# A change to a kernel

A Trainium2 kernel in raw Bass. Each change is traced through the code before it is run; then its result is given, and at the end why.

## The inputs

From the reference program:

~~~python
D_MODEL = 1024
BATCH = 1
SEQ = 512
DEPTH = 1
HEAD_DIM = 64
A_HEADS = 8
DIL_PATTERNS = ((128, 1), (512, 4), (2048, 16))
DIL_BLOCK = 128
B_HEADS = 8
B_KV_HEADS = 2
B_GROUP = B_HEADS // B_KV_HEADS
CMP_LEN = 32
CMP_STRIDE = 16
CMP_HIDDEN = 128
SEL_BLOCK = 64
SEL_TOPN = 16
SEL_Q_CHUNK = 64
CMP_OVERLAP = (1.0, 2.0, 2.0, 2.0, 1.0)
WIN_LEN = 512
WIN_BLOCK = 128
N_BRANCH = 3
REL_BUCKETS = 32
REL_MAX_DIST = 2048
N_HEADS_TOTAL = A_HEADS + B_HEADS
FFN_HIDDEN = ((-(-8 * D_MODEL // 3)) + 255) // 256 * 256
RMS_EPS = 1e-6
A_WIDTH = A_HEADS * HEAD_DIM
B_WIDTH = B_HEADS * HEAD_DIM
KV_WIDTH = B_KV_HEADS * HEAD_DIM
GATE_WIDTH = B_HEADS * N_BRANCH
IN_SPLITS = (A_WIDTH, A_WIDTH, A_WIDTH, B_WIDTH, KV_WIDTH, KV_WIDTH, KV_WIDTH, KV_WIDTH, KV_WIDTH, KV_WIDTH, GATE_WIDTH)
IN_WIDTH = sum(IN_SPLITS)
SCALE = HEAD_DIM ** -0.5
DEPTH_2 = 2
GRID_W = 64
CTX_LEN = 256
AXIS_DIM = HEAD_DIM // 2
ROPE_THETA = 10000.0
EPS = 1e-6
Q_BLOCK = 128
N_MOD = 6
GLA_HEADS = 4
def setup_inputs(seed=0):
    out = dict(first_inputs(seed))
    for name, value in second_inputs(seed + 1).items():
        if name != "x":
            out[name + "_2"] = value
    return out
def setup_inputs(seed=0):
    import zlib
    import numpy as np
    out = dict(_drawn_inputs(seed))
    spreads = {}
    factors = {'norm1_g': 4.904,
     'rel_bias': 3.523,
     'cmp_k_b1': 8.0,
     'cmp_v_b1': 5.941,
     'norm2_g': 3.127,
     'norm_mix_2': 5.705,
     'norm_ffn_2': 3.452,
     'gla_gate_b_2': 4.685,
     'gla_out_norm_2': 8.0,
     'att_q_norm_2': 8.0,
     'att_k_norm_2': 8.0,
     'swa_sink_2': 8.0,
     'swa_q_norm_2': 8.0,
     'swa_k_norm_2': 8.0,
     'router_group_b_2': 7.654,
     'router_expert_b_2': 7.583}
    for name, (base, spread) in spreads.items():
        noise = np.random.default_rng([zlib.crc32(name.encode()), seed]).standard_normal(out[name].shape)
        drawn = base * np.exp(spread * noise) if base else spread * noise
        out[name] = jnp.asarray(drawn.astype(out[name].dtype))
    for name, factor in factors.items():
        out[name] = (out[name] * factor).astype(out[name].dtype)
    return out
~~~

## The kernel

This version passes the check below. Parts that the changes do not touch are left out, as marked.

~~~python
from contextlib import ExitStack
import itertools
import numpy as np
import concourse.bass as bass
from concourse import mybir
F32 = mybir.dt.float32
U8, U32, I32 = mybir.dt.uint8, mybir.dt.uint32, mybir.dt.int32
ALU = mybir.AluOpType
ACT = mybir.ActivationFunctionType
AXX = mybir.AxisListType.X
P = 128
D = 1024
DK = D // P
SEQ, CTX = 512, 256
ST, CT = SEQ // P, CTX // P
NT = ST + CT
# ... lines 17 to 21 left out
AQ, AK, AV, BQ = 0, 512, 1024, 1536
# ... lines 23 to 36 left out
PLACES = 4
# ... lines 38 to 69 left out
    full = np.stack([np.stack([co, co], 2), np.stack([-si, si], 2)], 1).reshape(SEQ, 2, HD)
# ... lines 71 to 88 left out
    def __init__(self, sem):
        self.sem, self.total = sem, 0
    def reserve(self, n):
        base = self.total
        self.total += n
        return base
class Chain:
    def __init__(self, eng, sem):
        self.eng, self.sem, self.n = eng, sem, 0
# ... lines 98 to 104 left out
    def __init__(self, k, owners, first=0, count=8, lane=0, turn=0):
        self.k, self.owners, self.first, self.count, self.turn = k, owners, first, count, turn
        self.full_sem, self.taken_sems = k.lanes[lane]
        self.full = self.full_sem.reserve(len(owners))
        self.base = {e: self.taken_sems[e].reserve(sum(o == e for o in owners)) for e in ("act", "dve")}
    def bank(self, u):
        return self.k.ps[:, (self.first + (u + self.turn) % self.count) % 8, :]
    def may_fill(self, pe, u):
        if u >= self.count:
            self.taken(pe, u - self.count)
    def taken(self, eng, v):
        o = self.owners[v]
        eng.wait_ge(self.taken_sems[o].sem, self.base[o] + self.owners[:v + 1].count(o))
    def filled(self, ins):
        ins.then_inc(self.full_sem.sem, 1)
    def await_full(self, eng, u):
        eng.wait_ge(self.full_sem.sem, self.full + u + 1)
    def take(self, u, ins):
        ins.then_inc(self.taken_sems[self.owners[u]].sem, 1)
# ... lines 124 to 126 left out
    def __init__(self, k):
        self.k = k
# ... lines 129 to 137 left out
    def __init__(self, k, *parts):
        super().__init__(k)
        self.parts = parts
# ... lines 141 to 152 left out
def alternate(n):
    return ["act" if i % 2 else "dve" for i in range(n)]
class Ring:
    def __init__(self, k):
        self.k, self.loads, self.next = k, [], 0
        self.landed_at, self.count = [], [0] * SLOTS
        self.early, self.behind = set(), {}
# ... lines 160 to 165 left out
    def slot(self, n):
        return self.k.ring[:, n % SLOTS, :]
    def await_landed(self, pe, n):
        pe.wait_ge(self.k.landed[n % SLOTS], self.landed_at[n])
# ... lines 170 to 173 left out
        for n, parts in enumerate(self.loads):
# ... lines 175 to 187 left out
        for place, src in self.loads[n]:
# ... lines 189 to 201 left out
    def __init__(self, k, lhs, nk, w, width, tiles, take, owners=None, rows=P, norm=None):
        super().__init__(k)
        self.lhs, self.tiles, self.take_fn, self.nk, self.rows = lhs, tiles, take, nk, rows
        self.blocks = []
# ... lines 206 to 210 left out
        self.banks = Banks(k, owners or alternate(n))
        done = lambda eng, i: self.banks.taken(eng, n - len(tiles) + i)
        self.norm = norm(done) if callable(norm) else norm and TileNorm(k, norm, done, 0 if n == 8 else 4, inside=True)
        self.stores = callable(norm)
        self.begun, self.between, self.after = 0, None, None
# ... lines 216 to 220 left out
        c0, cn, slots = self.blocks[0]
# ... lines 222 to 229 left out
        for c0, cn, slots in self.blocks[:-1] if self.norm else self.blocks:
# ... lines 231 to 258 left out
        c0, cn, slots = self.blocks[-1]
# ... lines 260 to 275 left out
        for c0, cn, _ in self.blocks:
# ... lines 277 to 299 left out
    PARTS = *((p, j) for p in ("P1", "P5", "P6", "P4", "P7", "P2") for j in range(3)), ("P3", 0), ("P3", 1)
# ... lines 301 to 309 left out
        self.b11, self.b12, self.b22, self.b21 = quarter(0, 0), quarter(0, 1), quarter(1, 1), quarter(1, 0)
# ... lines 311 to 315 left out
        self.made, self.added = k.sums_made.reserve(len(self.SUMS)), k.partials_added.reserve(len(self.ADDS))
        self.full = k.parts_full.reserve(len(self.PARTS))
        self.norm = norm(self.tile_done)
# ... lines 319 to 321 left out
    def after_sum(self, eng, name):
        eng.wait_ge(self.k.sums_made.sem, self.made + self.SUMS.index(name) + 1)
    def after_add(self, eng, name):
        eng.wait_ge(self.k.partials_added.sem, self.added + self.ADDS.index(name) + 1)
    def after_part(self, eng, name):
        eng.wait_ge(self.k.parts_full.sem, self.full + self.PARTS.index(name) + 1)
# ... lines 328 to 338 left out
    def part(self, pe, name, rows, weights, j, who, used=0):
# ... lines 340 to 349 left out
        k, both = self.k, (0, 1)
# ... lines 351 to 354 left out
            self.part(pe, "P1", high1, self.loaded(self.b11, j), j, both).then_inc(k.parts_full.sem, 1)
        self.after_sum(pe, ("T1", 2))
        for j in range(3):
            self.part(pe, "P5", self.extra, self.blended(j), j, both, 0 if j else 9).then_inc(k.parts_full.sem, 1)
# ... lines 359 to 363 left out
            self.part(pe, "P6", high1, self.blended(j), j, both, 1 if j == 2 else 0).then_inc(k.parts_full.sem, 1)
        for j in range(3):
            self.after_sum(pe, ("T4", min(j + 1, 2)))
            self.part(pe, "P4", low2, self.blended(j), j, both, 1 if j < 2 else 0).then_inc(k.parts_full.sem, 1)
# ... lines 368 to 370 left out
            self.part(pe, "P7", low1, self.blended(j), j, both, (5, 1, 0)[j]).then_inc(k.parts_full.sem, 1)
# ... lines 372 to 374 left out
            self.part(pe, "P2", high2, self.loaded(self.b21_again, j), j, both).then_inc(k.parts_full.sem, 1)
# ... lines 376 to 457 left out
class OutBySeven(Stage):
# ... lines 459 to 461 left out
    PARTS = tuple((p, i) for p in ("P1", "P2", "P3", "P6", "P5", "P7", "P4") for i in range(2))
# ... lines 463 to 469 left out
        self.b11, self.b22 = quarter(0, 0), quarter(1, 1)
        self.t2 = k.rg.pass_over(2)
        self.t1 = self.t2 + 1
        self.b12, self.b21 = quarter(0, 1), quarter(1, 0)
        self.s1, self.s2, self.s4, self.s3 = [k.T[:, at:at + 1024].rearrange("p (c n) -> p c n", c=4) for at in (6144, 7168, 8192, 10240)]
        self.made, self.added = k.sums_made.reserve(len(self.SUMS)), k.partials_added.reserve(len(self.ADDS))
        self.full = k.parts_full.reserve(len(self.PARTS))
        self.norm = TileNorm(k, norm, self.tile_done, 0, inside=True)
        self.between, self.after = None, None
    def after_sum(self, eng, name):
        eng.wait_ge(self.k.sums_made.sem, self.made + self.SUMS.index(name) + 1)
    def after_add(self, eng, *name):
        eng.wait_ge(self.k.partials_added.sem, self.added + self.ADDS.index(name) + 1)
    def after_part(self, eng, *name):
        eng.wait_ge(self.k.parts_full.sem, self.full + self.PARTS.index(name) + 1)
# ... lines 485 to 488 left out
    def part(self, pe, name, i, rows, weights, used=0):
# ... lines 490 to 500 left out
        k, rg = self.k, self.k.rg
# ... lines 502 to 531 left out
    def vector(self, dve, ch):
        k, rg = self.k, self.k.rg
        low1, low2, high1, high2 = self.quadrant(0, 0), self.quadrant(1, 0), self.quadrant(0, 1), self.quadrant(1, 1)
        b11, b12, b21, b22, t1, t2 = (rg.slot(n) for n in (self.b11, self.b12, self.b21, self.b22, self.t1, self.t2))
        def made(out, a, b, op=ALU.subtract):
# ... lines 537 to 582 left out
def copy(eng, name, out, src, scale=None):
    if name == "act":
        return eng.activation(out, src, ACT.Copy, scale=1.0 if scale is None else scale)
    if scale is None:
        return eng.tensor_copy(out, src)
    return eng.tensor_scalar(out, src, scale, None, ALU.mult)
class Norm(Stage):
    def __init__(self, k, sets, banks=8):
        super().__init__(k)
        self.sets = sets
        self.tiles = [t for ts, _, _ in sets for t in ts]
        self.units = [(i, c) for i in range(len(sets)) for c in range(DK)]
        self.banks = Banks(k, alternate(len(self.units)), 0, banks)
        self.sq = k.norm_squares.reserve(len(self.tiles))
        self.rt = k.norm_roots.reserve(1)
        self.hn = k.norm_rows.reserve(len(self.tiles))
    def scalar(self, act, ch):
# ... lines 600 to 604 left out
        t0, t1 = self.tiles[0], self.tiles[-1] + 1
        act.activation(k.ss2[:, t0:t1], k.ss2[:, t0:t1], ACT.Sqrt).then_inc(k.norm_roots.sem, 1)
        self._take(act, "act")
    def vector(self, dve, ch):
        k = self.k
        t0, t1 = self.tiles[0], self.tiles[-1] + 1
# ... lines 611 to 644 left out
def norm_stage(k, sets, banks=8):
# ... lines 646 to 648 left out
class TileNorm(Stage):
    def __init__(self, k, sets, ready, first, hn=None, inside=False):
# ... lines 651 to 654 left out
        self.pairs = [t for ts, _, _ in sets for t in ts[::2]]
        self.behind = {2 * p + 2: [p] for p in range(len(self.pairs) - 1)} if inside else {}
        self.rest = range(len(self.pairs) - 1 if inside else 0, len(self.pairs))
        self.units = [(i, t, c) for i, x in enumerate(sets) for t in x[0][::2] for c in range(0, DK, 2)]
        self.banks = Banks(k, alternate(len(self.units)), first, 4, lane=2)
# ... lines 660 to 686 left out
    def pair_taken(self, pe, p):
        self.banks.taken(pe, 4 * p + 2)
        self.banks.taken(pe, 4 * p + 3)
# ... lines 690 to 699 left out
    def take(self, eng, name, p):
        k = self.k
        for u in range(4 * p, 4 * p + 4):
# ... lines 703 to 705 left out
            _, gain, shift = self.sets[i]
# ... lines 707 to 718 left out
    def __init__(self, k, sets, ready, first):
        Stage.__init__(self, k)
        self.ready, self.hn = ready, k.HN
        self.tiles = [t for ts, _, _ in sets for t in ts]
        self.scales = [(gain, shift) for ts, gain, shift in sets for _ in ts]
        n = len(self.tiles)
        self.banks = Banks(k, alternate(2 * n), first, 4, lane=2)
        self.squares, self.roots, self.rows = k.norm_squares.reserve(n), k.norm_roots.reserve(n), k.norm_rows.reserve(n)
# ... lines 727 to 750 left out
    def taken(self, pe, i):
        self.banks.taken(pe, 2 * i)
        self.banks.taken(pe, 2 * i + 1)
class RowAndTileNorm:
    def __init__(self, k, sets, gain, hn, done, ctx_landed, away, late):
        self.k, self.gain, self.hn, self.done, self.away, self.late = k, gain, hn, done, away, late
        self.squares, self.roots, self.rows = k.row_squares.reserve(ST), k.row_roots.reserve(ST), k.row_normed.reserve(ST)
        self.stored, self.stored_last = k.small_landed.reserve(16 * (ST + len(late))), k.last_row_stored.reserve(16)
        def ready(eng, i):
            if i < 2:
                eng.wait_ge(ctx_landed[0].sem, ctx_landed[1])
            else:
                eng.wait_ge(k.row_normed.sem, self.rows + i - 1)
        self.norm = TileNorm(k, sets, ready, 0, hn, inside=True)
        self.behind, self.pairs = {1: [0], 2: [1]}, self.norm.pairs
        self.ctx_landed = ctx_landed
# ... lines 767 to 794 left out
    def take(self, eng, name, p):
        self.norm.take(eng, name, p)
# ... lines 797 to 812 left out
    def rows_stored(self, eng):
        eng.wait_ge(self.k.small_landed.sem, self.stored + 16 * (ST + len(self.late)))
        eng.wait_ge(self.k.last_row_stored.sem, self.stored_last + 16)
class Transposes(Stage):
    def __init__(self, k, units):
        super().__init__(k)
        self.units = units
        self.banks = Banks(k, alternate(len(units)))
    def tensor(self, pe):
        for u, (src, rows, tiles, dst, scale) in enumerate(self.units):
# ... lines 823 to 827 left out
        for u, (src, rows, tiles, dst, scale) in enumerate(self.units):
# ... lines 829 to 836 left out
class PairAttention(Stage):
    def __init__(self, k, packs, width, probs, off_t, sbufs, tbanks, recips, loads=None, side=None, before=0):
        super().__init__(k)
        self.before, self.then = before, None
# ... lines 841 to 843 left out
        self.units = [(pi, ui, u) for pi, pk in enumerate(packs) for ui, u in enumerate(pk["units"])]
# ... lines 845 to 847 left out
        owners, self.chunks, self.rb = [], [[] for _ in self.units], {}
# ... lines 849 to 880 left out
        self.add = k.packs_added.reserve(sum(not pk["first"] for pk in packs))
# ... lines 882 to 899 left out
    def score_pieces(self, u, h):
        at, out = 0, []
        for kT, kn, q in u["keys"]:
            done = 0
            while done < kn:
                place = at + (h * self.width if self.wide else 512 * h)
# ... lines 906 to 1050 left out
    def vector(self, dve, ch):
# ... lines 1052 to 1055 left out
        for i in range(N + 4):
# ... lines 1057 to 1112 left out
            if pi is not None:
# ... lines 1114 to 1127 left out
                if pi:
                    self.t.await_full(dve, self.rb[pi - 1])
# ... lines 1130 to 1135 left out
                dve.tensor_copy(wide, rd3.unsqueeze(3).to_broadcast(shape)).then_inc(k.recips_done.sem, 1)
# ... lines 1137 to 1163 left out
    for _ in range(n):
        pe.matmul(k.ps[:, bank, 0:P], k.ident[:, :], k.ident[:, :], start=True, stop=True)
class Load(Stage):
    def __init__(self, k, pairs):
        super().__init__(k)
        self.pairs = pairs
        self.base = k.small_landed.reserve(16 * len(pairs))
    def gpsimd(self, pool, ch):
        for dst, src in self.pairs:
            pool.dma_start(dst, src).then_inc(self.k.small_landed.sem, 16)
        pool.wait_ge(self.k.small_landed.sem, self.base + 16 * len(self.pairs))
class ModStart(Stage):
    def __init__(self, k):
        super().__init__(k)
        self.clear = k.step_done.reserve(1)
# ... lines 1179 to 1191 left out
class ModSums:
    ROUNDS = [(l, r) for l in range(2) for r in range(3)]
    HOOKS = 20
    def __init__(self, k, A, dram, bank, slots, acc, biases):
        self.k, self.A, self.dram, self.bank, self.slots, self.acc, self.biases = k, A, dram, bank, slots, acc, biases
        n = len(self.ROUNDS)
        self.last = [next(h for h in range(self.HOOKS) if 16 * i + 15 in self.steps(h)) for i in range(n)]
        self.landed = [k.mod_landed[s].reserve(16 * len(range(s, n * DK, len(slots)))) for s in range(len(slots))]
        self.bias, self.used = k.mod_bias_landed.reserve(64 * n), k.mods_used.reserve(n * DK)
        self.full, self.added = k.mods_full.reserve(n), k.mods_added.reserve(n)
        self.turned, self.taken = k.mods_turned.reserve(n), k.mods_taken.reserve(n)
        self.stored = k.mods_stored.reserve(16 * 16)
# ... lines 1204 to 1245 left out
    def vector(self, dve, ch, h):
        k = self.k
        for s in self.steps(h):
# ... lines 1249 to 1258 left out
            else:
                ins = dve.scalar_tensor_tensor(acc, w, by, acc, ALU.mult, ALU.add)
# ... lines 1261 to 1264 left out
        for i, last in enumerate(self.last):
            l, r = self.ROUNDS[i]
            if h == last + 1:
                dve.wait_ge(k.mods_full.sem, self.full + i + 1)
                dve.wait_ge(k.mod_bias_landed.sem, self.bias + 64 * (i + 1))
                if self.stores_before(i):
                    dve.wait_ge(k.mods_stored.sem, self.stored + self.stores_before(i))
                halves = lambda x: x.rearrange("p (a n) -> p a n", a=2)
                dve.tensor_tensor(halves(k.modrow[:, :]), halves(k.ps[:, self.bank, :]), self.biases[i % 2],
                                  ALU.add).then_inc(k.mods_added.sem, 1)
            if h == last + 2:
                dve.wait_ge(k.mods_turned.sem, self.turned + i + 1)
# ... lines 1277 to 1294 left out
    def scalar_end(self, act):
        act.wait_ge(self.k.mods_stored.sem, self.stored + 16 * 16)
class Start(Stage):
    def __init__(self, k, x, sets, pairs):
        super().__init__(k)
        self.x, self.pairs = x, pairs
        self.small = k.small_landed.reserve(16 * len(pairs))
        self.set_eps = k.step_done.reserve(1)
        def ready(eng, i):
            if i == 0:
                eng.wait_ge(k.step_done.sem, self.set_eps + 1)
            eng.wait_ge(k.x_landed_in[i], 16)
        self.norm = TileNorm(k, sets, ready, 0)
    def small_landed(self, eng):
        eng.wait_ge(self.k.small_landed.sem, self.small + 16 * len(self.pairs))
    def gpsimd(self, pool, ch):
        for dst, src in self.pairs:
            pool.dma_start(dst, src).then_inc(self.k.small_landed.sem, 16)
    def scalar(self, act, ch):
        k = self.k
        for t in range(ST):
            act.dma_start(k.X[:, t, :], self.x[t * P:(t + 1) * P, :]).then_inc(k.x_landed_in[t], 16)
# ... lines 1317 to 1333 left out
    def turned(self, eng):
        self.norm.banks.taken(eng, 6)
        self.norm.banks.taken(eng, 7)
class BiasRows(Stage):
    def __init__(self, k, table, hot, buf):
        super().__init__(k)
        self.table, self.hot, self.buf = table, hot, buf
        self.banks = Banks(k, ["dve"] * 4, 4, 4, lane=2)
        self.units = [(s, c0, min(512, ROW - c0)) for s in range(2) for c0 in (0, 512)]
    def tensor(self, pe):
        for u, (s, c0, cn) in enumerate(self.units):
            self.banks.may_fill(pe, u)
            self.banks.filled(pe.matmul(self.banks.bank(u)[0:8, 0:cn], self.table[:, 8 * s:8 * s + 8],
                                        self.hot[:, s, c0:c0 + cn], start=True, stop=True))
    def vector(self, dve, ch):
        for u, (s, c0, cn) in enumerate(self.units):
            self.banks.await_full(dve, u)
            self.banks.take(u, dve.tensor_copy(self.buf[:, s, c0:c0 + cn], self.banks.bank(u)[0:8, 0:cn]))
class BiasSpread(Stage):
    def __init__(self, k, buf, dram, spread, rows):
# ... lines 1354 to 1363 stand in the diff
    def __init__(self, k, A, kraw, vraw):
        super().__init__(k)
        self.raw, self.slots, self.w1 = [kraw, vraw], [], [A["cmp_k_w1"][0], A["cmp_v_w1"][0]]
        self.blk_ready = k.step_done.reserve(2)
        self.hid_full = k.psum_full.reserve(2)
        self.hid_done = k.gates_done.reserve(2)
        self.kc_full = k.psum_full.reserve(2)
        self.blk = [k.cmpblk(i) for i in range(2)]
        self.hid = k.cmphid
# ... lines 1373 to 1377 left out
    def products(self, pe, i, half):
# ... lines 1379 to 1382 left out
        k.rg.await_landed(pe, n)
# ... lines 1384 to 1402 left out
    def blocks(self, dve):
# ... lines 1404 to 1410 left out
    def taken(self, dve):
        k = self.k
        dve.wait_ge(k.psum_full.sem, self.kc_full + 1)
        dve.tensor_copy(k.kcmp[:, :], k.ps[:, 4, 0:NCMP])
        dve.wait_ge(k.psum_full.sem, self.kc_full + 2)
        dve.tensor_copy(k.vcmp[0:NCMP, :], k.ps[0:NCMP, 5, 0:2 * HD])
    def gelu(self, act, i):
        k = self.k
        act.wait_ge(k.psum_full.sem, self.hid_full + i + 1)
        for g in range(2):
            act.activation(self.hid[:, i, g * NCMP:(g + 1) * NCMP], k.ps[:, 4 + 2 * i + g, 0:NCMP],
                           ACT.Gelu_apprx_tanh, bias=k.b1[:, i:i + 1])
# ... lines 1423 to 1431 stand in the diff
            self.slots.append((cn, [plan_columns(k, w, k0, 4, c0, cn) for k0 in (0, 4)]))
            for kind, at, n, dst, scale in items:
# ... lines 1434 to 1447 stand in the diff
        for u, (b, kind, at, n, t, _, _) in enumerate(self.units):
            cn, slots = self.slots[b]
# ... lines 1450 to 1464 stand in the diff
            if b in self.INSIDE and i % 2 == 0:
                self.compress.products(pe, self.INSIDE.index(b), i // 2)
            if b == self.END and i == 0:
                self.compress.tensor(pe)
            if u == self.last_of(b):
                pe.drain().then_inc(k.weights_used, 4 if b in self.INSIDE else 2)
# ... lines 1471 to 1483 stand in the diff
            if u == len(self.units) - 1:
                preload(act, k, ACT.Exp)
            self._take(act, "act", u)
            if u == self.last_of(self.READY) + 2:
                act.wait_ge(k.step_done.sem, self.compress.blk_ready + 2)
                act.activation(k.gate3[:, :, :], k.Zb(IN_W)[:, :, GL:GL + 24], ACT.Sigmoid).then_inc(k.step_done.sem, 1)
            if x[0] in self.INSIDE and u == self.last_of(x[0]):
                self.compress.gelu(act, self.INSIDE.index(x[0]))
    def vector(self, dve, ch):
        k = self.k
        for u, x in enumerate(self.units):
# ... lines 1495 to 1500 stand in the diff
                self.banks.taken(dve, 1)
                self.compress.blocks(dve)
            if u == self.last_of(self.READY) + 3:
                dve.tensor_scalar(k.sink[:, :], k.sink[:, :], -1.0, None, ALU.mult)
# ... lines 1505 to 1507 left out
                dve.tensor_tensor(g, g, k.cmpvalid[:, :].unsqueeze(2).to_broadcast((P, ST, 8)), ALU.mult)
# ... lines 1509 to 1511 left out
    def __init__(self, k, zw, parts, tmp, rope):
        super().__init__(k)
        self.zw, self.parts, self.tmp, self.rope = zw, parts, tmp, rope
        self.asked = k.norm_mean.reserve(len(parts))
        self.got = k.norm_roots.reserve(len(parts))
# ... lines 1517 to 1574 left out
class EvenIn(Stage):
    ORDER = ([4, 5, 0, 1, 2, 3], [5, 4, 3, 2, 1, 0])
# ... lines 1577 to 1632 left out
    def rank(self, pe):
        k = self.k
        k.rg.await_landed(pe, self.rank_slot)
# ... lines 1636 to 1649 left out
    def begin(self, pe, norm, projection):
# ... lines 1651 to 1654 left out
        self.k.rg.await_landed(pe, self.rank_slot)
# ... lines 1656 to 1658 left out
        for s in self.qk_slots:
            self.k.rg.await_landed(pe, s)
        self.column_part(pe, 0, 2, c0, cn)
    def column_block(self, pe, p):
        k = self.k
        for s in self.qk_slots:
            k.rg.await_landed(pe, s)
# ... lines 1666 to 1685 left out
    def units(self, pe, n):
        k = self.k
        for x in range(self.unit, self.unit + n):
            b, t = x // NT, x % NT
            c0, cn, slots = self.blocks[b]
            if t == 0:
                for s in slots:
                    k.rg.await_landed(pe, s)
# ... lines 1694 to 1748 left out
    def output(self, pe, t):
# ... lines 1750 to 1753 left out
        before = [self.ORDER[d].index(t) for d in range(2)]
# ... lines 1755 to 1781 left out
    def head_copies(self, act, which):
        for i in which:
            src, dst, ts, scale = self.pairs[i]
# ... lines 1785 to 1845 left out
    def copies(self, act, n):
        z = self.k.Zb(EV_W)
        for x in range(self.copied, self.copied + n):
            b, t = x // NT, x % NT
            c0, cn, _ = self.blocks[b]
# ... lines 1851 to 1919 left out
    def score_copies(self, dve, lv):
        k = self.k
        for v in range(NT):
# ... lines 1923 to 1926 left out
            if lv < 0:
                eye = k.ident[:, :].unsqueeze(1).to_broadcast((P, 4, P))
                ins = dve.scalar_tensor_tensor(acc, ps, 2.0, eye, ALU.mult, ALU.mult)
# ... lines 1930 to 1948 left out
    def state_sums(self, dve, ch, i):
        k = self.k
        for d in range(2):
# ... lines 1952 to 1957 left out
            for p in range(2):
                ins = dve.scalar_tensor_tensor(k.gS[:, d, i, p, :], k.gS[:, d, i - 1, p, :], k.gdecay[:, d, p * NT + t:p * NT + t + 1],
# ... lines 1960 to 1997 left out
    def __init__(self, k, pairs):
        super().__init__(k)
        self.pairs = pairs
        self.base = k.gate_rows.reserve(16 * len(pairs))
# ... lines 2002 to 2006 left out
class RowStores(Stage):
# ... lines 2008 to 2022 left out
    def place(self, i):
        return self.k.Z[:, 5120 + D * i:5120 + D * (i + 1)]
# ... lines 2025 to 2054 left out
class Router(Stage):
    def __init__(self, k, l, tiles, stores, rows_gate):
        super().__init__(k)
        self.l, self.tiles, self.stores, self.rows_gate = l, tiles, stores, rows_gate
        self.lots = [(0, len(tiles) - 2), (len(tiles) - 2, len(tiles))]
        self.banks = Banks(k, ["act", "dve", "dve"], 0 if len(tiles) == NT else 4, 4)
        self.e = k.step_done.reserve(4)
        self.gate = k.small_landed.reserve(16 * len(rows_gate))
        self.freed = k.places_free.reserve(1)
# ... lines 2064 to 2106 left out
    def vector(self, dve, ch):
# ... lines 2108 to 2166 left out
        spread = lambda x: x.unsqueeze(2).to_broadcast((P, n, 4, 4))
# ... lines 2168 to 2177 left out
class Dispatch(Stage):
    def __init__(self, k, n, router):
        super().__init__(k)
        self.n, self.m, self.router = n, quads_bound(n * P), router
        self.banks = Banks(k, ["dve"] * 5)
        self.hot = k.step_done.reserve(3)
        self.ready = k.lists_ready.reserve(1)
        self.tokens = k.tokens_ready.reserve(1)
        self.gathers = None
# ... lines 2187 to 2207 left out
    def vector(self, dve, ch):
# ... lines 2209 to 2246 left out
        pairs = lambda x: x.rearrange("p (a n) m -> p a n m", a=2)
# ... lines 2248 to 2270 left out
    def __init__(self, k, l, A, router, dispatch, gu_full, y_full, y_stored, back, late_back, gates):
        self.k, self.w, self.m, self.gu_full, self.y_full, self.y_stored = k, A["experts"][l], dispatch.m, gu_full, y_full, y_stored
        self.n0 = k.rg.lend(self)
        self.router, self.freed, self.lists = router, router.freed, dispatch.ready
        self.raised = [t.sem for t in k.gu_landed + k.down_landed if t.reserve(1 if l == 0 else 0) == 0]
        self.gu_landed = [t.reserve(32 * len(range(a, NEXP, PLACES))) for a, t in enumerate(k.gu_landed)]
        self.down_landed = [t.reserve(16 * len(range(a, NEXP, DOWNS))) for a, t in enumerate(k.down_landed)]
        self.back, self.late_back, self.gates = back, late_back, gates
        self.tiles_back, self.late_tiles_back = k.tiles_back.reserve(16 * len(back)), k.late_tiles_back.reserve(16 * len(late_back))
        self.gates_landed = k.gates_landed.reserve(16 * len(gates))
        self.early = []
# ... lines 2282 to 2349 left out
class Experts(Stage):
# ... lines 2351 to 2375 left out
    def tensor(self, pe):
# ... lines 2377 to 2421 left out
        e, before = w.expert_of(pe, 0), None
        for t in range(m):
# ... lines 2424 to 2438 left out
            before, e = e, after
# ... lines 2440 to 2596 left out
    def __init__(self, k, tiles, y, out, back):
        super().__init__(k)
        self.back, back.combine = back, self
        self.tiles, self.y, self.out = tiles, y, out
        n = len(tiles)
        self.stored = k.out_stored.reserve(16 * n)
        self.landed = [k.token_landed[i].reserve(32) for i in range(n)]
        self.done = k.both_done.reserve(n)
# ... lines 2605 to 2632 left out
class CombineProject(Stage):
# ... lines 2634 to 2775 left out
    def place(self, u):
        if u < 2 * ST:
            return u // 2, OQ + 512 * (u % 2), 512, 8, 8 * u
        t = u - 2 * ST
        return t, OK_, 256, 2, 8 * 2 * ST + 2 * t
    def copy_unit(self, act, u):
        t, c0, cn, _, _ = self.place(u)
        self.banks.await_full(act, u)
        self.banks.take(u, act.activation(self.k.Zb(OD_W)[:, t, c0:c0 + cn], self.banks.bank(u)[:, 0:cn], ACT.Copy))
    def head_roots(self, act, u):
        k = self.k
        t, c0, _, heads, at = self.place(u)
# ... lines 2788 to 2855 left out
    def head_norm(self, dve, ch, u):
        k = self.k
        t, c0, _, heads, at = self.place(u)
# ... lines 2859 to 2879 left out
class GatedTurned(Stage):
# ... lines 2881 to 2894 left out
    def unit(self, pe, u, columns):
        k, s, half, which = self.k, self.slots[u // 4], u // 2 % 2, u % 2
# ... lines 2897 to 2900 left out
    def begin(self, pe, u, norm=None):
        if norm:
            norm.pair_taken(pe, 0)
        for s in self.slots[0]:
            self.k.rg.await_landed(pe, s)
        self.unit(pe, u, slice(0, self.n // 2))
        self.begun.add(u)
    def tensor(self, pe):
        k = self.k
        for u in range(2 * self.chunks):
            s, half, which = self.slots[u // 4], u // 2 % 2, u % 2
            if u % 4 == 0:
                k.rg.await_landed(pe, s[0])
                k.rg.await_landed(pe, s[1])
# ... lines 2915 to 2922 left out
    def scalar(self, act, ch):
        k = self.k
        for i in range(self.chunks):
            self.gu.await_full(act, 2 * i)
# ... lines 2927 to 2931 left out
    def vector(self, dve, ch):
        k = self.k
        for i in range(self.chunks):
            self.gu.await_full(dve, 2 * i + 1)
# ... lines 2936 to 2939 left out
def two_blocks(nc, A, C, out, scratch):
    ctx = ExitStack()
    with ctx:
# ... lines 2943 to 2947 left out
        def tally(name):
            return Tally(sem(name))
# ... lines 2950 to 2996 left out
        T = k.T
        k.rT, k.rC = T[:, 10240:11008], T[:, 11008:11008 + NT * 16].rearrange("p (t e) -> p t e", e=16)
        k.HN = T[:, 0:NT * D].rearrange("p (t n) -> p t n", n=D)
        qkT = T[:, 0:14 * SEQ].rearrange("p (b n) -> p b n", n=SEQ)
# ... lines 3001 to 3091 left out
        k.row_mods_landed, k.row_gains_ready, k.tokens_ready = tally("row_mods_landed"), tally("row_gains_ready"), tally("row_tokens_ready")
        k.moe_sems = {n: tally("moe_" + n) for n in ("x_transposed", "x_out_act", "x_out_dve", "gu_half", "gu_full", "silu_ready", "hid_ready",
                                                     "hid_transposed", "hid_out", "y_full", "y_out_act", "y_out_dve")}
        k.x_landed, k.second_landed = tally("rows_landed"), tally("second_rows_landed")
        k.token_landed = [tally(f"token_rows_landed_{i}") for i in range(NT)]
        k.y_stored = tally("y_stored")
        k.out_stored = tally("out_stored")
# ... lines 3099 to 3104 stand in the diff
        k.mod_landed = [tally(f"mod_weights_landed_{i}") for i in range(3)]
        k.mod_bias_landed, k.mods_used = tally("mod_bias_landed"), tally("mods_used")
        k.mods_full, k.mods_added, k.mods_turned, k.mods_taken, k.mods_stored = (
            tally("mods_" + n) for n in ("full", "added", "turned", "taken", "stored"))
        k.lanes = [(tally(f"psum_full_{i}"), {"act": tally(f"psum_taken_by_scalar_{i}"), "dve": tally(f"psum_taken_by_vector_{i}")})
# ... lines 3110 to 3120 left out
        pairs = [(k.cmpmask[:, :, :], C["cmpmask"]), (k.cmpvalid[:, :], C["cmpvalid"]),
# ... lines 3122 to 3132 left out
        bias_rows = T[0:8, 8192:8192 + 2 * ROW].rearrange("p (a n) -> p a n", a=2)
# ... lines 3134 to 3140 left out
        def to_z(w, off=0):
            z = k.Zb(w)
            return lambda eng, name, ch, t, c0, cn, ps: copy(eng, name, z[:, t, off + c0:off + c0 + cn], ps)
        def cols(z, c, n=P):
            return lambda t: z[:, t, c:c + n]
        def head_pair(z, c0, r):
            return cols(z, c0 + r * P)
        scale = HD ** -0.5
        begin, rows_of_bias = Start(k, A["x"][0], [(seq, gain(0), None)], first), BiasRows(k, table, hot, bias_rows)
# ... lines 3150 to 3166 stand in the diff
                           ap=[[ROW - 1, P], [1, 512]])
        def causal(q, kk, vcol, q0):
            units = []
            for low, high in ((0, 3), (1, 2)):
                at, n = (low + 1) * P, (low + high + 2) * P
                units.append(dict(cmp=False, n=n, tiles=[(low, 0, at), (high, at, n - at)],
                                  keys=[(lambda h: qkT[64 * h:64 * h + 64, kk, :], (i + 1) * P,
# ... lines 3174 to 3269 left out
        pairs = []
# ... lines 3271 to 3327 left out
        def _(sp):
            k.rg.fill(sp)
        @block.tensor
        def _(pe):
# ... lines 3332 to 3335 left out
        def _(dve):
# ... lines 3337 to 3341 left out
        def _(act):
# ... lines 3343 to 3347 left out
        def _(pool):
# ... lines 3349 to 3390 left out
def build(nc, inputs):
    arrays, A, C = {}, {}, {}
    for dst, src, tag in ((A, lay_out(inputs), "in"), (C, shape_constants(), "const")):
        for n, v in src.items():
            arrays[f"{tag}_{n}"] = v
            dst[n] = nc.dram_tensor(f"{tag}_{n}", v.shape, mybir.dt.from_np(v.dtype), kind="ExternalInput").ap()
    out = nc.dram_tensor("out_x", (1, SEQ, D), F32, kind="ExternalOutput").ap()
    scratch = {"bias": nc.dram_tensor("bias_rows", (16, ROW), F32, kind="Internal").ap(),
               "spread": nc.dram_tensor("bias_spread", (16, P, ROW), F32, kind="Internal").ap(),
               "h": [nc.dram_tensor(f"moe_rows_{l}", (n * P, D), F32, kind="Internal").ap() for l, n in enumerate((NT, ST))],
               "y": [nc.dram_tensor(f"moe_out_{l}", (quads_bound(n * P), P, D), F32, kind="Internal").ap()
                     for l, n in enumerate((NT, ST))],
               "away": nc.dram_tensor("rows_away", (NT * P, D), F32, kind="Internal").ap(),
               "mods": nc.dram_tensor("mod_rows", (2, 2, 6144), F32, kind="Internal").ap()}
    stages = two_blocks(nc, A, C, out, scratch)
    return arrays, stages
def kernel(**inputs):
# ... lines 3408 to 3410 left out
    arrays, _ = build(nc, inputs)
    r = run_bass_kernel_spmd(nc, [arrays], core_ids=[0])
    return r.results[0]["out_x"]
~~~

## The check

Each version is built for the chip and then run in the instruction-level simulator with its race detector on. The run must end, and the outputs must be finite and agree with the reference within bounds. A version can fail by a data race, a semaphore race, a deadlock, NaN or inf, wrong values, a read of memory that it has not written, or a refusal by the build. The simulator fills memory that was never written with NaN and refuses most reads of bytes that still belong to an earlier tile.

## Change 1, to the kernel above

~~~diff
--- before.py
+++ after.py
@@ -1354,10 +1354,12 @@
         super().__init__(k)
         self.buf, self.dram, self.spread, self.rows = buf, dram, spread, rows
         self.stored = k.small_landed.reserve(16)
+    def rows_stored(self, eng):
+        eng.wait_ge(self.k.small_landed.sem, self.stored + 16)
     def gpsimd(self, pool, ch):
         self.rows.banks.taken(pool, 3)
         pool.dma_start(self.dram.rearrange("(a h) n -> h a n", a=2), self.buf).then_inc(self.k.small_landed.sem, 16)
-        pool.wait_ge(self.k.small_landed.sem, self.stored + 16)
+        self.rows_stored(pool)
         rows = bass.AP(tensor=self.dram.tensor, offset=self.dram.offset, ap=[[ROW, 16], [0, P], [1, ROW]])
         pool.dma_start(self.spread, rows).then_inc(self.k.bias_spread, 16)
 class Compress(Stage):
@@ -1423,9 +1425,15 @@
         act.drain().then_inc(k.gates_done.sem, 1)
 class InProjection(Stage):
     READY, INSIDE, END = 2, (3, 4), 5
-    def __init__(self, k, w, blocks, load, compress, start, bias_rows):
+    PARTS = "P1", "P2", "P3", "P6", "P5", "P7", "P4"
+    PLACES = {"P1": (0, 0), "P2": (1, 0), "P3": (1, 256), "P4": (2, 0), "P5": (2, 256), "P6": (3, 0), "P7": (3, 256)}
+    DONE = "U2", "U43", "row1", "row2"
+    def __init__(self, k, w, blocks, load, compress, start, bias_rows, tokens, weights, joined, rows_stored):
         super().__init__(k)
         self.slots, self.units, self.load, self.compress = [], [], load, compress
+        self.t1, self.t2, self.t3, self.t4 = tokens
+        self.s1, self.s2, self.s4, self.s3 = [weights[:, 512 * i:512 * i + 512].rearrange("p (c n) -> p c n", c=4) for i in range(4)]
+        self.joined, self.rows_stored = joined, rows_stored
         self.start, self.bias_rows = start, bias_rows
         for b, items in enumerate(blocks):
             c0, cn = items[0][1], sum(x[2] for x in items)
@@ -1434,14 +1442,108 @@
                 self.units += [(b, kind, at - c0, n, t, dst, scale) for t in (range(ST) if kind == "rows" else [0])]
             if b in self.INSIDE:
                 self.compress.plan(self.INSIDE.index(b))
-        owners = ["act" if dst is None else x for x, (*_, dst, _) in zip(alternate(len(self.units)), self.units)]
-        self.banks = Banks(k, owners, 0, 4, lane=1)
+        self.plain = {u: i for i, u in enumerate(u for u, x in enumerate(self.units) if x[1] != "pair")}
+        self.pairs = [u for u, x in enumerate(self.units) if x[1] == "pair"][::2]
+        takers = alternate(len(self.units))
+        self.banks = Banks(k, ["act" if self.units[u][5] is None else takers[u] for u in self.plain], 0, 4, lane=1)
+        n = len(self.pairs)
+        self.full, self.done = k.pair_full.reserve(7 * n), k.pair_done.reserve(4 * n)
+        self.copied, self.made, self.turned_sums = k.pair_copied.reserve(n), k.pair_sums.reserve(4 * n), k.token_sums.reserve(4)
         self.gated = k.step_done.reserve(1)
         self.early = None
     def gpsimd(self, pool, ch):
         self.early.prefetch(pool)
     def last_of(self, b):
         return max(u for u, x in enumerate(self.units) if x[0] == b)
+    def after_part(self, eng, p, name):
+        eng.wait_ge(self.k.pair_full.sem, self.full + 7 * p + self.PARTS.index(name) + 1)
+    def after_done(self, eng, p, name):
+        eng.wait_ge(self.k.pair_done.sem, self.done + 4 * p + self.DONE.index(name) + 1)
+    def after_copy(self, eng, p):
+        eng.wait_ge(self.k.pair_copied.sem, self.copied + p + 1)
+    def after_sum(self, eng, p, i):
+        eng.wait_ge(self.k.pair_sums.sem, self.made + 4 * p + i)
+    def place(self, name):
+        bank, at = self.PLACES[name]
+        return self.k.ps[:, bank, at:at + 256]
+    def weights_of(self, p):
+        b, _, at = self.units[self.pairs[p]][:3]
+        cn, slots = self.slots[b]
+        halves = [self.k.rg.slot(n)[:, 0:4 * cn].rearrange("p (c n) -> p c n", c=4) for n in slots]
+        return [[w[:, :, at + P * i:at + P * i + P] for w in halves] for i in range(2)]
+    def bank_free(self, pe, u, p, name):
+        bank = self.PLACES[name][0]
+        before = u - 1 - (self.pairs[p] < u)
+        if before in self.plain:
+            self.banks.taken(pe, self.plain[before] - 3 + bank)
+        elif bank == 0:
+            self.after_copy(pe, p - 1)
+        else:
+            self.after_done(pe, p - 1, {1: "row1", 2: "row2", 3: "U43"}[bank])
+    def parts(self, pe, u, p, names):
+        k, h = self.k, self.k.HT
+        (a11, a12), (a21, a22) = self.weights_of(p)
+        operands = {"P1": (a11, h[:, 0:4, 0:256]), "P2": (a12, h[:, 4:8, 0:256]), "P3": (self.s4, h[:, 4:8, 256:512]), "P4": (a22, self.t4),
+                    "P5": (self.s1, self.t1), "P6": (self.s2, self.t2), "P7": (self.s3, self.t3)}
+        for name in names:
+            if name in ("P1", "P2", "P6", "P5"):
+                self.bank_free(pe, u, p, name)
+            if name == "P3":
+                self.after_sum(pe, p, 3)
+            if name == "P7":
+                self.after_sum(pe, p, 4)
+            if p == 0 and name == "P6":
+                pe.wait_ge(k.token_sums.sem, self.turned_sums + 4)
+            w, x = operands[name]
+            for c in range(4):
+                tokens = x[:, c // 2, c % 2, :] if name in ("P4", "P7") else x[:, c, :]
+                last = pe.matmul(self.place(name), w[:, c, :], tokens, start=(c == 0), stop=(c == 3))
+            last.then_inc(k.pair_full.sem, 1)
+    def token_sums(self, dve):
+        k, h = self.k, self.k.HT
+        for p in range(2):
+            self.start.norm.pair_taken(dve, p)
+        b11, b12, b21, b22 = h[:, 0:4, 0:256], h[:, 0:4, 256:512], h[:, 4:8, 0:256], h[:, 4:8, 256:512]
+        two = lambda x: x.rearrange("p (t c) n -> p t c n", t=2)
+        for i, (out, a, b) in enumerate(((self.t1, b12, b11), (self.t2, b22, self.t1), (self.t3, two(b22), two(b12)),
+                                         (self.t4, two(b21), two(self.t2)))):
+            if i:
+                dve.wait_ge(k.token_sums.sem, self.turned_sums + i)
+            dve.tensor_tensor(out, a, b, ALU.subtract).then_inc(k.token_sums.sem, 1)
+    def weight_sums(self, dve, p, which):
+        k = self.k
+        if p == len(self.pairs):
+            return
+        (a11, a12), (a21, a22) = self.weights_of(p)
+        for n in self.slots[self.units[self.pairs[p]][0]][1]:
+            k.rg.await_landed(dve, n)
+        for i in which:
+            out, a, b, op = ((self.s1, a21, a22, ALU.add), (self.s2, self.s1, a11, ALU.subtract),
+                             (self.s4, a12, self.s2, ALU.subtract), (self.s3, a11, a21, ALU.subtract))[i]
+            if i:
+                self.after_sum(dve, p, i)
+            dve.tensor_tensor(out, a, b, op).then_inc(k.pair_sums.sem, 1)
+    def join(self, dve, p, name):
+        k, j = self.k, self.joined
+        u = self.pairs[p]
+        scale = self.units[u][6] or 1.0
+        two = lambda x: x.rearrange("p (a n) -> p a n", a=2)
+        bcast = lambda x: x.unsqueeze(1).to_broadcast((P, 2, 256))
+        if name == "U2":
+            self.after_part(dve, p, "P6")
+            self.after_copy(dve, p)
+            out, x, y = j[:, 768:1024], self.place("P6"), j[:, 0:256]
+        elif name == "U43":
+            self.after_part(dve, p, "P7")
+            self.after_done(dve, p, "U2")
+            out, x, y = two(j[:, 256:768]), k.ps[:, 2:4, 256:512], bcast(j[:, 768:1024])
+        elif name == "row1":
+            self.after_done(dve, p, "U43")
+            out, x, y = self.units[u][5], k.ps[:, 1, :], j[:, 0:512]
+        else:
+            self.after_part(dve, p, "P4")
+            out, x, y = two(self.units[u + 1][5]), two(k.ps[:, 2, :]), bcast(j[:, 512:768])
+        dve.scalar_tensor_tensor(out, x, scale, y, ALU.mult, ALU.add).then_inc(k.pair_done.sem, 1)
     def tensor(self, pe):
         k = self.k
         self.start.turned(pe)
@@ -1450,15 +1552,26 @@
             if u == 0 or self.units[u - 1][0] != b:
                 for s in slots:
                     k.rg.await_landed(pe, s)
-            self.banks.may_fill(pe, u)
-            for c in range(DK):
-                w = k.rg.slot(slots[c // 4])[:, 0:4 * cn].rearrange("p (c n) -> p c n", c=4)[:, c % 4, at:at + n]
-                if kind == "turned":
-                    last = pe.matmul(self.banks.bank(u), w, k.HT[:, c, 0:SEQ], start=(c == 0), stop=(c == DK - 1))
-                else:
-                    last = pe.matmul(self.banks.bank(u)[:, 0:n], k.HT[:, c, t * P:(t + 1) * P], w,
-                                     start=(c == 0), stop=(c == DK - 1))
-            self.banks.filled(last)
+            if kind == "pair":
+                p = sum(x <= u for x in self.pairs) - 1
+                self.parts(pe, u, p, self.PARTS[4:] if u > self.pairs[p] else self.PARTS[:4])
+            else:
+                f = self.plain[u]
+                self.banks.may_fill(pe, f)
+                if u >= 4 and self.units[u - 1 - f % 4][1] == "pair":
+                    p = sum(x <= u for x in self.pairs) - 1
+                    if f % 4:
+                        self.after_done(pe, p, {1: "row1", 2: "row2", 3: "U43"}[f % 4])
+                    else:
+                        self.after_copy(pe, p)
+                for c in range(DK):
+                    w = k.rg.slot(slots[c // 4])[:, 0:4 * cn].rearrange("p (c n) -> p c n", c=4)[:, c % 4, at:at + n]
+                    if kind == "turned":
+                        last = pe.matmul(self.banks.bank(f), w, k.HT[:, c, 0:SEQ], start=(c == 0), stop=(c == DK - 1))
+                    else:
+                        last = pe.matmul(self.banks.bank(f)[:, 0:n], k.HT[:, c, t * P:(t + 1) * P], w,
+                                         start=(c == 0), stop=(c == DK - 1))
+                self.banks.filled(last)
             if u == 0:
                 self.bias_rows.tensor(pe)
             i = u - self.last_of(b) + 3
@@ -1471,13 +1584,39 @@
     def _take(self, eng, name, u):
         z = self.k.Zb(IN_W)
         b, kind, at, n, t, dst, scale = self.units[u]
-        if self.banks.owners[u] != name:
+        if kind == "pair":
+            p = sum(x <= u for x in self.pairs) - 1
+            if name == "act" and u in self.pairs:
+                self.after_sum(eng, p, 1)
+                if p:
+                    self.after_done(eng, p - 1, "row1")
+                self.after_part(eng, p, "P1")
+                eng.activation(self.joined[:, 0:256], self.place("P1"), ACT.Copy, scale=scale or 1.0).then_inc(self.k.pair_copied.sem, 1)
+            elif name == "dve" and u in self.pairs:
+                self.join(eng, p, "U2")
+            elif name == "dve":
+                nearby = u + 1 in self.pairs
+                self.join(eng, p, "U43")
+                self.join(eng, p, "row1")
+                if nearby:
+                    self.weight_sums(eng, p + 1, (0, 1, 2))
+                self.join(eng, p, "row2")
+                if nearby:
+                    self.weight_sums(eng, p + 1, (3,))
             return
-        self.banks.await_full(eng, u)
-        if kind == "turned":
-            self.banks.take(u, copy(eng, name, dst, self.banks.bank(u), scale))
-        else:
-            self.banks.take(u, copy(eng, name, z[:, t, scale:scale + n], self.banks.bank(u)[:, 0:n]))
+        f = self.plain[u]
+        if self.banks.owners[f] == name:
+            self.banks.await_full(eng, f)
+            if kind == "turned":
+                self.banks.take(f, copy(eng, name, dst, self.banks.bank(f), scale))
+            else:
+                self.banks.take(f, copy(eng, name, z[:, t, scale:scale + n], self.banks.bank(f)[:, 0:n]))
+        if name == "dve" and u + 2 in self.pairs:
+            if u + 2 == self.pairs[0]:
+                self.rows_stored(eng)
+            else:
+                self.after_part(eng, sum(x <= u for x in self.pairs) - 1, "P4")
+            self.weight_sums(eng, sum(x <= u for x in self.pairs), range(4))
     def scalar(self, act, ch):
         k = self.k
         for u, x in enumerate(self.units):
@@ -1495,6 +1634,7 @@
             self._take(dve, "dve", u)
             if u == 0:
                 self.bias_rows.vector(dve, ch)
+                self.token_sums(dve)
             if u == self.last_of(self.READY):
                 dve.wait_ge(k.small_landed.sem, self.load.base + 16 * len(self.load.pairs))
                 self.banks.taken(dve, 0)
@@ -3099,6 +3239,8 @@
         k.scores_spilled = tally("scores_spilled")
         k.head_squares, k.head_roots, k.heads_normed = tally("head_squares"), tally("head_roots"), tally("heads_normed")
         k.both_done = tally("both_done")
+        k.pair_full, k.pair_done, k.pair_copied = tally("pair_products_full"), tally("pair_results_done"), tally("pair_firsts_copied")
+        k.pair_sums, k.token_sums = tally("pair_weight_sums"), tally("token_sums")
         k.last_row_stored = tally("last_row_stored")
         k.sums_made, k.partials_added, k.parts_full = tally("sums_made"), tally("partials_added"), tally("product_parts_full")
         k.mods_ready = sem("mods_ready")
@@ -3150,17 +3292,23 @@
         z = k.Zb(IN_W)
         def turned(at, dst, scale=None):
             return ("turned", at, P, dst, scale)
+        def paired(at, dst, scale=None):
+            return ("pair", at, P, dst, scale)
         def rows(at, n, mine=False):
             return ("rows", at, n, None if mine else z, at)
+        def spare_columns(t):
+            return z[:, t:t + 2, BQ:BQ + 512].rearrange("p t (c n) -> p t c n", c=2)
         blocks = [[turned(KC, rawT[:, 0, :]), turned(VC, rawT[:, 1, :]), turned(KSL, qkT[:, 12, :]), rows(VSL, P)],
                   [turned(KW, qkT[:, 13, :]), rows(VW, P + 24, True)],
-                  [turned(AQ + b * P, qkT[:, b, :], scale) for b in range(4)],
-                  [turned(AK + b * P, qkT[:, 4 + b, :]) for b in range(4)],
+                  [paired(AQ + b * P, qkT[:, b, :], scale) for b in range(4)],
+                  [paired(AK + b * P, qkT[:, 4 + b, :]) for b in range(4)],
                   [rows(AV, 512)],
-                  [turned(BQ + b * P, qkT[:, 8 + b, :], scale) for b in range(4)]]
+                  [paired(BQ + b * P, qkT[:, 8 + b, :], scale) for b in range(4)]]
         start, spread, small = ModStart(k), BiasSpread(k, bias_rows, scratch["bias"], scratch["spread"], rows_of_bias), Load(k, pairs)
         projection = InProjection(k, A["w_in"][0], blocks, small, Compress(k, A, rawT[:, 0, :], rawT[:, 1, :]),
-                                  begin, rows_of_bias)
+                                  begin, rows_of_bias,
+                                  [k.X[:, t, :].rearrange("p (c n) -> p c n", c=4) for t in range(ST, NT)] +
+                                  [spare_columns(t) for t in (0, 2)], T[:, 9216:11264], T[:, 8192:9216], spread.rows_stored)
         add(Together(k, begin, start, spread, small, projection))
         def bias_of(h):
             return bass.AP(tensor=scratch["spread"].tensor, offset=scratch["spread"].offset + h * P * ROW + 127,
~~~

### Trace

1. The diff, hunk by hunk.
- `BiasSpread`: its wait on `small_landed` moves into `rows_stored(eng)`.
- `InProjection.__init__`: token sums t1 to t4, weight sums s1 to s4 (512 columns each), `joined`, the `plain` and `pairs` lists, `Banks` over plain units only, and counters `pair_full`, `pair_done`, `pair_copied`, `pair_sums`, `token_sums`.
- New methods: seven 256-column products in PSUM banks 0 to 3, the sums on DVE, and four joins.
- `tensor` and `_take`: pair units go through `parts` and `join`; plain units get index `f`.
- `vector`: `token_sums` after unit 0.
- `two_blocks`: five tallies. Blocks 2, 3 and 5 become pairs. t1 and t2 lie in X tiles 4 and 5, t3 and t4 in z columns 1536:2048, `weights` in T 9216:11264, `joined` in T 8192:9216.

2. Unit numbers. Block 0 is units 0-6, block 1 is 7-11, block 2 is 12-15, block 3 is 16-19, block 4 is 20-23, block 5 is 24-27. `pairs` = [12, 14, 16, 18, 24, 26]. `plain` maps 0-11 to themselves and 20-23 to 12-15.

3. Is the algebra right? s1=a21+a22, s2=s1-a11, s4=a12-s2, s3=a11-a21; t1=b12-b11, t2=b22-t1, t3=b22-b12, t4=b21-t2. U2=P1+P6. U43 reads `k.ps[:, 2:4, 256:512]`, which is P5 and P7, giving U4=U2+P5 in j[256:512] and U3=U2+P7 in j[512:768]. row1 = [P2|P3]+[P1|U4]; row2 = [P4|P5]+U3. With t4 negated these are the four output quadrants. P1 is scaled in its copy and every other product through the scalar, so the scale is applied once. t3 and t4 are indexed `x[:, c // 2, c % 2, :]`, which matches `(t c)`. Values agree.

4. Are operands legal? Each `scalar_tensor_tensor` has one PSUM input and one SBUF input, both starting at partition 0. Shapes match: [P,256], [P,2,256], [P,512], [P,2,256]. Each product takes 1 KiB, within one bank.

5. Bank reuse between pairs. At u=12, `before` is 11, so bank b waits for plain unit 8+b. At u=13, P5 also gets `before`=11 and waits for unit 10. At u=14, bank 0 waits for copy 0, bank 1 for row1, bank 3 for U43; at u=15, bank 2 waits for row2. At u=20-23 (f=12-15), `u - 1 - f % 4` is 19, and the waits are copy, row1, row2, U43 of pair 3. At u=24 and u=25, `before`=23 and the waits are plain units 12-15. Each wait names the last reader of that bank.

6. Sums. At u=10, DVE waits `rows_stored` and makes all four for pair 0. At u=13, U43 has waited for P7, so P3, P6, P5 and P7 have finished with s4, s2, s1 and s3 before pair 1 overwrites them. At u=22, `after_part(3, "P4")` precedes pair 4's sums. P1's copy waits `after_sum(p, 1)`, so ACT cannot write `joined` before `rows_stored` at p=0, and for later pairs row1 is waited. DVE's ring reads finish before P7 can run, hence before the PE drain that raises `weights_used`.

7. Could a counter be met by other increments? `small_landed` reaches `stored + 16` before pool passes its own identical wait and issues Load's DMAs, so no later increment can fill the count. `pair_full` follows PARTS order, and the Trainium skill states that matmuls complete in program order. `pair_done` and `pair_sums` are raised by DVE alone. `token_sums` waits after each step, and P6 waits for 4 before any t operand is used.

8. A cycle? DVE at u=15 awaits block 3's slots before row2, while PE's P4 at u=15 needs nothing later than pair 1's fourth sum. At u=22 DVE awaits block 5's slots; PE's unit 23 needs plain unit 11 taken and U43 of pair 3, both earlier on DVE. No printed wait closes a cycle. The ring's size is left out.

9. New memory. Token sums start after `pair_taken` 0 and 1, so HT is complete. X tiles 4 and 5 and the spare z columns are written before being read; their other users stand in left-out lines.

10. Accesses inside one pair, bank by bank. Bank 0 holds P1 only. Bank 1 holds P2 and P3, and row1 follows U43, which waited for P7, so both are complete. Bank 3 holds P6 at columns 0:256 and P7 at 256:512. U2 waits `after_part(dve, p, "P6")` and the copy of P1, then reads bank 3. PE goes on to P5 and then P7; P7 waits only `self.after_sum(pe, p, 4)`. For p=0 that sum was made at u=10, long before U2. For p=1 it is made after row2 of pair 0, still before U2. Does anything order P7's write against U2's read? `bank_free` is called only for `("P1", "P2", "P6", "P5")`, and for P7 no such wait exists. The columns are disjoint, but the bank and all four quadrants are shared.

11. The same question for bank 2. U43 waits for P7 and U2 and reads P5 at bank 2, columns 256:512. PE issues P4 into bank 2, columns 0:256, directly after P7, with no wait. Four matmuls of P4 can therefore run while U43 reads. The reverse order is not enforced either: of the joins, only row2 waits for P4.

12. Does disjointness of columns excuse this? The Trainium skill's PSUM page says that a TensorE write and a VectorE read of one bank and quadrant at once raise a collision even on disjoint columns, with readers getting wrong data, and that the guard must be by bank, not by address. The zero region is no trouble: start=True clears bits, not data, and each group in the bank ends before the next begins.

13. Weighing. Values, bank reuse between pairs, sums and counters close by named lines. The one open fault is PE and DVE on the same bank without an order, P7 against U2 first and P4 against U43 next, in every pair. If the detector treats PSUM by bank this is met at pair 0; if it compares bytes only, the version would pass. The forecast is an unordered PSUM bank access, with real doubt about the detector's granularity.

Verdict before the run: it fails with a data race (chance of passing: 45 in 100).

### Result

The version failed with a data race.

~~~text
PsumBankConflict: PSUM bank conflict (core 0): DVE READ(ps) and the earlier PE WRITE(ps) both use PSUM bank 3, partitions 0-31, and nothing orders them: the earlier instruction is PE instruction #156 and engine DVE is only synchronized with PE instructions through #148.
Prior Instruction I-1133 :  PE Matmult out=[dt.float32@ps_set+1792:[[4096, 128], [1, 256]]] in=[dt.float32@Z_set+4632:[[14016, 128], [1, 256]], dt.float32@T_set+11136:[[11264, 128], [1, 128]]] start_tensor_calc=False stop_tensor_calc=True tile_size=(128, 128) tile_position=(0, 0)  update:S[pair_products_full]++1
Current Instruction I-11719 : DVE TensorScalarPtr wait:S[pair_firsts_copied]>=1 out=[dt.float32@T_set+8960:[[11264, 128], [1, 256]]] in=[dt.float32@ps_set+1536:[[4096, 128], [1, 256]], 0.125, dt.float32@T_set+8192:[[11264, 128], [1, 256]]] op0=AluOpType.mult reverse0=False op1=AluOpType.add reverse1=False apply_transpose=False is_tensor_scalar_addr=False is_scalar_tensor_tensor=True is_tensor_tensor_scan=False negate_second_output=False  update:S[pair_results_done]++1
~~~

## Trying a fix

Steps 10 and 11 found it. PE #156 is P7's last matmul (bank 3, offset 1792); the DVE read at 1536 is `U2`, synchronized only through #148, P6. P7 must wait for `U2`; P4, with the same slip in bank 2, for `U43`.

~~~diff
--- before.py
+++ after.py
@@ -1493,4 +1493,7 @@
             if name == "P7":
                 self.after_sum(pe, p, 4)
+                self.after_done(pe, p, "U2")
+            if name == "P4":
+                self.after_done(pe, p, "U43")
             if p == 0 and name == "P6":
                 pe.wait_ge(k.token_sums.sem, self.turned_sums + 4)
~~~

P7 now follows U2's read of bank 3, and P4 follows U43's read of bank 2. U2 needs only P6 and P1's copy, both from parts before P7, and U43 needs P7 but not P4, so the waits close no cycle. The counts come from `DONE` and only DVE raises them. The remaining risk is a fault hidden so far, most likely in the borrowed X, z or T columns, whose other users are left out. Chance of passing: 77 in 100.

The patched version passed the check.

The run confirms that the two waits remove the reported conflict and uncover no other in the simulator; the patched version was not run on a chip. The patch cures the fault and keeps the seven-product scheme. It gives up the overlap of `P7` with `U2` and of `P4` with `U43`. The `P4` line was not tested alone. Waits for `P7` in `U2` and for `P4` in `U43`, on DVE, would be another place.

## Why change 1 failed

The rule that decides is on the PSUM page of the Trainium skill: two engines are kept apart by bank and quadrant, so disjoint columns do not help. Before the change each unit held a whole bank, its one taker waited until it was full, and `may_fill` kept the next unit out until it was taken. A chip would be harmed if the accesses overlap: the page reports a collision error and wrong data for colliding readers.

The trace in hindsight. The forecast was right, by the true cause. Steps 10 and 12 decided it, and both hold. One clause of step 8 is false: it puts the taking of plain unit 11 on DVE, but its owner is ACT (`alternate` gives odd units to "act", and its `dst` is None); ACT takes it at its own unit 11, so the step's conclusion stands. The doubt of step 13 about the detector's granularity is settled: it objects to columns 0:256 against 256:512 of one bank. Step 11's second fault is not named by the message; the patched version orders it as well, so no run showed it alone. Step 8 on the ring and step 9 on other users of X and z rest on left-out lines.

To carry over. When several products are packed into one PSUM bank and another engine reads one of them early, check that every later matmul into that bank waits for the read, or that the read waits for it, even when the columns are disjoint.
